# A change to a kernel

A Trainium2 kernel in raw Bass. Each change is traced through the code before it is run; then its result is given, and at the end why.

## The inputs

From the reference program:

~~~python
D_MODEL = 1024
BATCH = 1
SEQ = 512
DEPTH = 1
N_HEADS_A = 8
HEAD_DIM = 64
WIDTH_A = N_HEADS_A * HEAD_DIM
IDX_HEADS = 8
IDX_DIM = 64
TOPK_MAX = 256
N_HEADS_B = 8
WIDTH_B = N_HEADS_B * HEAD_DIM
N_BUCKETS = 32
MAX_DISTANCE = 128
PEER_HEADS = 8
N_KEYS = 128
N_EXPERTS = N_KEYS * N_KEYS
PEER_QDIM = 256
PEER_HALF = PEER_QDIM // 2
PEER_TOPK = 16
Q_BLOCK = 128
TOK_CHUNK = 128
EPS = 1e-6
IN_SPLIT_SIZES = (WIDTH_A, WIDTH_A, WIDTH_A,
                  IDX_HEADS * IDX_DIM, IDX_DIM, IDX_HEADS,
                  WIDTH_B, WIDTH_B, WIDTH_B,
                  D_MODEL, D_MODEL)
IN_WIDTH = 3 * WIDTH_A + IDX_HEADS * IDX_DIM + IDX_DIM + IDX_HEADS + 3 * WIDTH_B + 2 * D_MODEL
CHUNK = 64
N_META = 16
D_MIX = D_MODEL
D_ATTN = D_MIX // 2
N_HEADS = D_ATTN // HEAD_DIM
D_POOL = D_MIX - D_ATTN
POOL_WINDOWS = (2, 4, 8, 16)
N_POOL_GROUPS = len(POOL_WINDOWS)
POOL_GROUP_DIM = D_POOL // N_POOL_GROUPS
D_IN = 3 * D_ATTN + N_HEADS + D_POOL
def setup_inputs(seed=0):
    out = dict(first_inputs(seed))
    for name, value in second_inputs(seed + 1).items():
        if name != "x":
            out[name + "_2"] = value
    return out
def setup_inputs(seed=0):
    import zlib
    import numpy as np
    out = dict(_drawn_inputs(seed))
    spreads = {}
    factors = {'b_ada': 5.187,
     'norm1_g': 4.415,
     'norm2_g': 3.623,
     'rel_bias': 3.854,
     'q_norm_w_2': 6.209,
     'k_norm_w_2': 8.0}
    for name, (base, spread) in spreads.items():
        noise = np.random.default_rng([zlib.crc32(name.encode()), seed]).standard_normal(out[name].shape)
        drawn = base * np.exp(spread * noise) if base else spread * noise
        out[name] = __import__('jax').numpy.asarray(drawn.astype(out[name].dtype))
    for name, factor in factors.items():
        out[name] = (out[name] * factor).astype(out[name].dtype)
    return out
~~~

## The kernel

This version passes the check below. Parts that the changes do not touch are left out, as marked.

~~~python
import concourse.bass as bass
from concourse import mybir
from contextlib import ExitStack, contextmanager
P = 128
D = 1024
KT = D // P
T = 512
TT = T // P
META = 16
L2 = META + T
NH, DH = 8, 64
HP = NH // 2
TOPK = 128
BUCKETS = 32
REL = T + P - 1
PH, NK, PK = 8, 128, 16
ADA = 6 * D // P
FF = 2816 // P
EPS = 1e-6
GATED, TAKEN = -1e30, -3e38
SLOTS = 4
G, GS = 2, 4
GROUPS = PK // G
BEST_AFTER = 2
IDX_SCALE = 64 ** -0.5 * 8 ** -0.5
B_ADA, G1, G2, GF, N1, N2, QN, PS, BF = 0, 48, 56, 64, 72, 80, 88, 90, 94
SMALL = 96
S_QK, S_KI, S_WI, S_V, S_GATE = 0, 20, 21, 22, 30
S_PROJ, S_OUT, S_WQ = 46, 54, 62
S_IN2, S_V2, S_FG, S_POOL, S_OUT2, S_UP, S_DOWN = 78, 90, 94, 95, 96, 104, 148
TILES = 172
SQ0, MS = [0, 8, 16, 24, 40], [0, 1, 2, 3, 12]
class Signal:
    CREDIT = 4
    def __init__(self, sem):
        self.sem = sem
    def ready(self, n):
        return n + 1 + self.CREDIT
    def free(self, n, depth):
        return n + 1 + self.CREDIT - depth
class Steps:
    def __init__(self, eng, sem):
        self.eng, self.sem, self.n, self.shift = eng, sem, 0, 0
    def __call__(self, instruction):
        instruction.then_inc(self.sem, 1)
        self.n += 1
    def wait(self):
        self.eng.wait_ge(self.sem, self.shift + self.n)
    @contextmanager
    def loop(self, count, per):
        with self.eng.Fori(0, count) as i:
            base, shift = self.n, self.shift
            self.shift = shift + i * per
            yield i
            assert self.n - base == per, (self.n - base, per)
        self.n, self.shift = base + per * count, shift
def program(nc, xT, metaT, cond, w_ada, small, onehot, rel_bias, w_stream, sub_keys, experts, outT):
    f32, u32 = mybir.dt.float32, mybir.dt.uint32
    ALU, ACT, AX = mybir.AluOpType, mybir.ActivationFunctionType, mybir.AxisListType.X
    rel_dram = nc.dram_tensor("rel_rows", (NH, REL + 1), f32, kind="Internal").ap()
    ctx = ExitStack()
    with ctx:
        def sb(name, shape, dtype=f32):
            return ctx.enter_context(nc.sbuf_tensor(name, shape, dtype))
        def sem(name):
            return ctx.enter_context(nc.semaphore(name))
        x = sb("x", [P, KT, L2])
        hn = sb("hn", [P, KT, L2])
        ring = sb("ring", [P, SLOTS, D])
        vec = sb("vec", [P, SMALL])
        mod = sb("mod", [P, ADA])
# ... lines 72 to 82 left out
        col = sb("col", [P, 16])
        rel_sb = sb("rel_sb", [BUCKETS, NH])
        ARENA = 36300
        arena = sb("arena", [P, ARENA])
        used = [0]
        def take(*shape):
            n = 1
            for s in shape:
                n *= s
            a = arena[:, used[0]:used[0] + n]
            used[0] += n
            assert used[0] <= ARENA, used[0]
            if len(shape) == 2:
                a = a.rearrange("p (a b) -> p a b", b=shape[1])
            if len(shape) == 3:
                a = a.rearrange("p (a b c) -> p a b c", b=shape[1], c=shape[2])
            return a
        qk = take(20, T)
        QI, KA, QA, KB, QB = 0, 4, 8, 12, 16
# ... lines 102 to 104 left out
        gates = take(16, T)
# ... lines 106 to 111 left out
        logit = [take(T) for _ in range(2)]
# ... lines 113 to 175 left out
        psum = ctx.enter_context(nc.psum_tensor("psum", [P, 8 * 512], f32))
        def bank(b, width=512, start=0):
            return psum[:, b * 512 + start:b * 512 + start + width]
        def seam(b, width=L2):
            return psum[:, (b + 1) * 512 - META:(b + 1) * 512 - META + width]
# ... lines 181 to 187 left out
        ada_ready = [sem(f"ada_ready{i}") for i in range(SLOTS)]
# ... lines 189 to 192 left out
        def signal(engine, name):
            s = Signal(sem(name))
            signals[engine].append(s)
            return s
        tile_done = signal("pe", "tile_done")
# ... lines 198 to 205 left out
        dense_dve = signal("dve", "dense_dve")
        dense_act = signal("act", "dense_act")
        rel_done = signal("pe", "rel_done")
        rel_copied = signal("dve", "rel_copied")
        idx_done = signal("pe", "idx_done")
        relu_done = signal("act", "relu_done")
# ... lines 212 to 229 left out
        a_done = signal("act", "a_done")
        yb_done = signal("pe", "yb_done")
        yb_taken = signal("dve", "yb_taken")
        key_done = signal("pe", "key_done")
        key_taken = signal("act", "key_taken")
        htok_done = signal("pe", "htok_done")
        htok_taken = signal("act", "htok_taken")
# ... lines 237 to 260 left out
        def start(eng, name):
            for s in signals[name]:
                eng.sem_inc(s.sem, Signal.CREDIT)
        def tell(eng, steps, s):
            steps.wait()
            eng.sem_inc(s.sem, 1)
        block = ctx.enter_context(nc.Block())
        @block.sync
        def _(sp_eng):
            eng = sp_eng
            eng.dma_start(x[:, :, META:], xT.rearrange("(k p) t -> p k t", p=P)).then_inc(x_loaded, 16)
            eng.dma_start(vec[:], small).then_inc(vec_loaded, 16)
            for j in range(SLOTS):
                eng.dma_start(ring[:, j, :], w_stream[j]).then_inc(ring_ready[j], 16)
            eng.dma_start(x[:, :, 0:META], metaT.rearrange("(k p) t -> p k t", p=P))\
               .then_inc(meta_loaded, 16)
            with eng.Fori(0, TILES // SLOTS - 1) as q:
                for j in range(SLOTS):
                    eng.wait_ge(tile_done.sem, tile_done.ready(q * SLOTS + j))
                    eng.dma_start(ring[:, j, :], w_stream[(q + 1) * SLOTS + j]).then_inc(ring_ready[j], 16)
            for m in range(KT):
                eng.wait_ge(o_ready.sem, o_ready.ready(m))
                eng.dma_start(outT[m * P:(m + 1) * P, :], outb[:, m, :]).then_inc(out_stored, 16)
            eng.wait_ge(out_stored, 16 * KT)
        @block.tensor
        def _(pe):
            mm = nc.tensor.matmul
            start(pe, "pe")
            def tile(t0, j, q=0, per=0):
                n = t0 + j
                pe.wait_ge(ring_ready[n % SLOTS], 16 * (n // SLOTS + 1) + q * (16 * per // SLOTS))
                return ring[:, n % SLOTS, :].rearrange("p (k m) -> p k m", m=P)
            def norm(c, with_meta):
                for k in range(KT):
                    pe.wait_ge(sq_ready.sem, sq_ready.ready(SQ0[c] + k))
                    if k == 0 and c:
                        pe.wait_ge(ms_ready.sem, ms_ready.ready(MS[c] - 1))
                    if with_meta:
                        mm(seam(2, META), ones[:], sq[:, k % 2, 0:META], start=k == 0, stop=k == KT - 1)
                    mm(bank(3), ones[:], sq[:, k % 2, META:], start=k == 0, stop=k == KT - 1)\
                        .then_inc(sq_used.sem, 1)
            def dense(out, w, rhs):
                for k in range(w.shape[1]):
                    last = mm(out, w[:, k, :], rhs[:, k, :], start=k == 0, stop=k == w.shape[1] - 1)
                return last
# ... lines 306 to 314 left out
            with pe.Fori(0, 5) as q:
                for j in range(4):
                    w = tile(S_QK, j, q, 4)
                    pe.wait_ge(dense_dve.sem, dense_dve.free(q * 4 + j, 2))
                    dense(bank(j % 2), w, rhs).then_inc(tile_done.sem, 1)
            w = tile(S_KI, 0)
            pe.wait_ge(dense_dve.sem, dense_dve.free(20, 2))
            dense(bank(0), w, rhs).then_inc(tile_done.sem, 1)
            w = tile(S_WI, 0)
            pe.wait_ge(dense_dve.sem, dense_dve.free(21, 2))
            for i in range(TT):
                for k in range(KT):
                    last = mm(bank(1, NH, i * NH), hn[:, k, META + i * P:META + (i + 1) * P], w[:, k, 0:NH],
                              start=k == 0, stop=k == KT - 1)
            last.then_inc(tile_done.sem, 1)
            with pe.Fori(0, 2) as q:
                for j in range(4):
                    w = tile(S_V, j, q, 4)
                    pe.wait_ge(dense_dve.sem, dense_dve.free(22 + q * 4 + j, 2))
                    for i in range(TT):
                        for k in range(KT):
                            last = mm(bank(j % 2, P, i * P), hn[:, k, META + i * P:META + (i + 1) * P],
                                      w[:, k, :], start=k == 0, stop=k == KT - 1)
                    last.then_inc(tile_done.sem, 1)
            pe.wait_ge(dense_dve.sem, dense_dve.ready(29))
            with pe.Fori(0, 4) as q:
                for j in range(4):
                    w = tile(S_GATE, j, q, 4)
                    pe.wait_ge(dense_act.sem, dense_act.free(q * 4 + j, 2))
                    dense(bank(j % 2), w, rhs).then_inc(tile_done.sem, 1)
            n = 0
            for i in range(1, TT):
                for h in range(NH):
                    pe.wait_ge(relu_done.sem, relu_done.free(n, 2))
                    r = slice(64 * (h % 2), 64 * (h % 2) + 64)
                    mm(bank(4 + n % 2, P * (i + 1)), qk[r, QI + h // 2, i * P:(i + 1) * P],
                       ki[r, 0:P * (i + 1)], start=True, stop=True).then_inc(idx_done.sem, 1)
                    n += 1
            units = [(e, i) for e in range(2) for i in range(TT)]
            U = len(units)
            pe.wait_ge(relu_done.sem, relu_done.ready(23))
            with pe.Fori(0, HP) as q:
                pe.wait_ge(staged.sem, staged.ready(q))
                for u in range(U + 1):
# ... lines 359 to 361 left out
                        pe.wait_ge(s_taken.sem, s_taken.free(q * U + u, 2))
                        mm(bank(2 + u % 2, P * (i + 1)), stage[0][r, i * P:(i + 1) * P],
                           stage[1][r, 0:P * (i + 1)], start=True, stop=True).then_inc(s_done.sem, 1)
                    if u >= 1:
                        w = u - 1
                        e, i = units[w]
                        pe.wait_ge(p_done.sem, p_done.ready(q * U + w))
# ... lines 369 to 404 left out
                                  stage_v[:, i, 64 * e:64 * e + 64], az[i], start=i == 0, stop=i == TT - 1)
                    last.then_inc(yb_done.sem, 1)
            pe.wait_ge(yb_taken.sem, yb_taken.ready(HP - 1))
            pe.wait_ge(dense_act.sem, dense_act.ready(15))
            with pe.Fori(0, 2) as q:
                for j in range(4):
                    w = tile(S_PROJ, j, q, 4)
                    pe.wait_ge(dense_dve.sem, dense_dve.free(30 + q * 4 + j, 2))
                    dense(bank(2 * (j % 2)), w[:, 0:4, :], y[:, 0:4, :])
                    dense(bank(2 * (j % 2) + 1), w[:, 4:8, :], y[:, 4:8, :]).then_inc(tile_done.sem, 1)
            pe.wait_ge(dense_dve.sem, dense_dve.ready(37))
            with pe.Fori(0, 2) as q:
                for j in range(4):
                    w = tile(S_OUT, j, q, 4)
                    pe.wait_ge(dense_dve.sem, dense_dve.free(38 + q * 4 + j, 2))
                    dense(bank(j % 2), w, gates[:, 0:KT, :]).then_inc(tile_done.sem, 1)
            norm(1, False)
            pe.wait_ge(hn_ready.sem, hn_ready.ready(1))
# ... lines 423 to 429 left out
            with pe.Fori(0, 4) as q:
                for j in range(4):
                    w = tile(S_WQ, j, q, 4)
                    pe.wait_ge(dense_act.sem, dense_act.free(16 + q * 4 + j, 2))
                    dense(bank(j % 2), w, rhs).then_inc(tile_done.sem, 1)
                    pe.wait_ge(dense_act.sem, dense_act.ready(16 + q * 4 + j))
                    pe.wait_ge(key_taken.sem, key_taken.free(q * 4 + j, 2))
                    for i in range(TT):
                        last = mm(bank(2 + j % 2, P, i * P), qh[j % 2][:, i * P:(i + 1) * P],
                                  keys[:, q * 4 + j, :], start=True, stop=True)
                    last.then_inc(key_done.sem, 1)
            def v_rows(n, g, first, last_one):
                s = g % GS
                pe.wait_ge(diag_done.sem, diag_done.ready(n + g))
                for c in range(G):
                    for a in range(2):
                        last = mm(bank(2 + a), diag[:, s, c * P:(c + 1) * P], rows[:, s, c, D + a * 512:D + (a + 1) * 512],
                                  start=first and c == 0, stop=last_one and c == G - 1)
                last.then_inc(rows_used.sem, 1)
# ... lines 449 to 466 left out
            with pe.Fori(0, 3) as q:
                for j in range(4):
                    w = tile(S_IN2, j, q, 4)
                    pe.wait_ge(dense_dve.sem, dense_dve.free(46 + q * 4 + j, 2))
                    dense(seam(4 + 2 * (j % 2), META), w, meta)
                    dense(bank(5 + 2 * (j % 2)), w, rhs).then_inc(tile_done.sem, 1)
            pe.wait_ge(dense_dve.sem, dense_dve.ready(57))
            for j in range(4):
                w = tile(S_V2, j)
                pe.wait_ge(dense_dve.sem, dense_dve.free(58 + j, 2))
                for k in range(KT):
                    mm(bank(4 + j % 2, P)[0:META, :], hn[:, k, 0:META], w[:, k, :], start=k == 0, stop=k == KT - 1)
                for i in range(TT):
# ... lines 480 to 540 left out
            for g in range(4):
                last = mm(bank(2 + g), w[:, g, :], pooled[:, g, :], start=True, stop=True)
            last.then_inc(tile_done.sem, 1)
            pe.wait_ge(dense_dve.sem, dense_dve.ready(62))
            with pe.Fori(0, 2) as q:
                for j in range(4):
                    w = tile(S_OUT2, j, q, 4)
                    pe.wait_ge(dense_dve.sem, dense_dve.free(63 + q * 4 + j, 2))
                    dense(bank(j % 2), w, mix).then_inc(tile_done.sem, 1)
            norm(4, False)
            pe.wait_ge(hn_ready.sem, hn_ready.ready(4))
            with pe.Fori(0, FF // 2) as q:
                for j in range(4):
                    w = tile(S_UP, j, q, 4)
                    if j % 2 == 0:
                        pe.wait_ge(dense_dve.sem, dense_dve.free(71 + q * 2 + j // 2, 2))
                    dense(bank(j), w, rhs).then_inc(tile_done.sem, 1)
            pe.wait_ge(dense_dve.sem, dense_dve.ready(71 + FF - 1))
            with pe.Fori(0, 2) as q:
                for m in range(4):
                    pe.wait_ge(o_ready.sem, o_ready.free(q * 4 + m, 2))
# ... lines 562 to 568 left out
        def _(act):
            op = nc.scalar.activation
            start(act, "act")
            steps = Steps(act, own["act"])
            def hold():
                act.sem_inc(held["act"], 1)
            act.dma_start(cvec[:], cond.to_broadcast([P, D])).then_inc(cond_loaded, 16)
# ... lines 576 to 579 left out
            def norm(c, first):
                for k in range(KT):
                    act.wait_ge(sq_used.sem, sq_used.free(SQ0[c] + k, 2))
                    op(sq[:, k % 2, first:], x[:, k, first:], ACT.Square).then_inc(sq_ready.sem, 1)
                act.wait_ge(ms_ready.sem, ms_ready.ready(MS[c]))
                op(rstd[:, first:], rstd[:, first:], ACT.Sqrt).then_inc(root_ready.sem, 1)
            act.wait_ge(x_loaded, 16)
            norm(0, META)
            with act.Fori(0, 4) as q:
                for j in range(4):
                    act.wait_ge(tile_done.sem, tile_done.ready(S_GATE + q * 4 + j))
                    hold()
                    op(gates[:, q * 4 + j, :], bank(j % 2), ACT.Sigmoid).then_inc(dense_act.sem, 1)
            act.wait_ge(rel_stored, 16)
            n = 0
            for i in range(1, TT):
# ... lines 596 to 598 left out
                    op(relu[n % 2][:, 0:P * (i + 1)], bank(4 + n % 2, P * (i + 1)), ACT.Relu)\
                        .then_inc(relu_done.sem, 1)
                    n += 1
            units = [(e, i) for e in range(2) for i in range(TT)]
            U = len(units)
            def softmax_pair(base, lg, width, copy):
                for u in range(U + 1):
                    if u < U:
                        w = width(units[u][1])
                        act.wait_ge(s_taken.sem, s_taken.ready(base + u))
                        op(lg[u % 2][:, 0:w], lg[u % 2][:, 0:w], ACT.Exp, bias=col[:, 2 + u % 2:3 + u % 2],
                           accum_out=col[:, 4 + u % 2:5 + u % 2]).then_inc(exp_done.sem, 1)
                    if u >= 1:
                        act.wait_ge(t_done.sem, t_done.ready(base + u - 1))
                        act.wait_ge(pv_done.sem, pv_done.free(base + u - 1, 2))
                        copy(u - 1, units[u - 1][1])
            def copy_a(u, i):
                op(probT[u % 2][:, 0:i + 1, :], bank(4 + u % 2, P * (i + 1)).rearrange("p (a b) -> p a b", b=P),
                   ACT.Copy).then_inc(t_taken.sem, 1)
            with act.Fori(0, HP) as q:
                softmax_pair(q * U, logit, lambda i: P * (i + 1), copy_a)
            with steps.loop(HP, 16) as q:
                for e in range(2):
                    act.wait_ge(yb_done.sem, yb_done.free(q * 2 + e, 1))
# ... lines 623 to 632 left out
                    for n, i in enumerate(reversed(range(TT))):
                        act.wait_ge(u_done.sem, u_done.ready(item + n))
                        op(az[i], us_all[n][:, 0:T - i * P], ACT.Exp).then_inc(a_done.sem, 1)
            act.wait_ge(x_ready.sem, x_ready.ready(0))
            norm(1, META)
            for n in range(TT):
                act.wait_ge(htok_done.sem, htok_done.ready(n))
                op(h_tok[:, n, :], psum[:, (4 + 2 * (n % 2)) * 512:(6 + 2 * (n % 2)) * 512], ACT.Copy)\
                    .then_inc(htok_taken.sem, 1)
            with act.Fori(0, 4) as q:
                for j in range(4):
                    act.wait_ge(tile_done.sem, tile_done.ready(S_WQ + q * 4 + j))
                    act.wait_ge(key_done.sem, key_done.free(q * 4 + j, 2))
                    op(qh[j % 2][:], bank(j % 2), ACT.Copy).then_inc(dense_act.sem, 1)
                    act.wait_ge(key_done.sem, key_done.ready(q * 4 + j))
                    hold()
                    op(sc[:, :, q * 4 + j, :], bank(2 + j % 2).rearrange("p (a b) -> p a b", b=P), ACT.Copy)\
                        .then_inc(key_taken.sem, 1)
            def best_weights(n):
                act.wait_ge(best_done.sem, best_done.ready(n))
                op(best[:], best[:], ACT.Exp, bias=col[:, 8:9], accum_out=col[:, 9:10])\
                    .then_inc(best_exp.sem, 1)
            def diagonals(n, g):
                s = g % GS
                act.wait_ge(coef_done.sem, coef_done.ready(n + g))
                for c in range(G):
                    ins = op(diag[:, s, c * P:(c + 1) * P], ident[:], ACT.Copy, scale=coef[:, s, c:c + 1])
                    if c == G - 1:
                        steps.wait()
                        ins.then_inc(diag_done.sem, 1)
                    else:
                        steps(ins)
            def gelus(n, best_n=None):
                for g in range(GROUPS):
                    act.wait_ge(pre_done.sem, pre_done.ready(n + g))
                    op(pre[:, g % GS, :], pre[:, g % GS, :], ACT.Gelu).then_inc(gelu_done.sem, 1)
                    diagonals(n, g)
                    if g == BEST_AFTER and best_n is not None:
                        best_weights(best_n)
            def sum_out(j):
                act.wait_ge(rows_used.sem, rows_used.ready(j * (PH * GROUPS) + (PH * GROUPS - 1)))
                act.wait_ge(f_done.sem, f_done.free(j, 1))
                op(acc[:], psum[:, 2 * 512:4 * 512], ACT.Copy).then_inc(acc_done.sem, 1)
            with act.Fori(0, PH) as h:
                best_weights(h)
# ... lines 678 to 688 left out
            act.wait_ge(meta_loaded, 16)
            norm(3, 0)
            for n in range(8):
                act.wait_ge(dense_dve.sem, dense_dve.ready(46 + n))
                act.wait_ge(sq_used.sem, sq_used.free(4 * KT + n, 2))
                op(sq[:, n % 2, :], big[:, n, :], ACT.Square).then_inc(sq_ready.sem, 1)
                act.wait_ge(ms_ready.sem, ms_ready.ready(4 + n))
# ... lines 696 to 700 left out
            for h in range(NH):
                act.wait_ge(cumr_done.sem, cumr_done.ready(h))
                op(cum_row[:, h, :], seam(4), ACT.Copy, scale=-1.0).then_inc(cumr_taken.sem, 1)
            def copy_2(u, i):
                steps(op(probT2[u % 2][:, TT, :], bank(0, P, (u % 2) * P), ACT.Copy))
                steps(op(probT2[u % 2][:, 0:i + 1, :],
                         bank(6 + u % 2, P * (i + 1)).rearrange("p (a b) -> p a b", b=P), ACT.Copy))
                steps.wait()
                act.sem_inc(t_taken.sem, 1)
# ... lines 710 to 713 left out
            with act.Fori(0, FF // 2) as q:
                for j in range(2):
                    act.wait_ge(tile_done.sem, tile_done.ready(S_UP + q * 4 + 2 * j))
                    act.wait_ge(dense_dve.sem, dense_dve.free(71 + q * 2 + j, 2))
                    op(silu[j][:], bank(2 * j), ACT.Silu).then_inc(up_silu.sem, 1)
        @block.gpsimd
        def _(pool):
# ... lines 721 to 773 left out
            def gathers(n, h):
                for g in range(GROUPS):
                    s = g % GS
                    pool.wait_ge(rows_used.sem, rows_used.free(n + g, GS))
                    pool.sem_inc(held["pool"], 1)
                    steps(nc.gpsimd.tensor_copy(eslot[:, s, :], eidx[:, 0, bass.ds(h * PK + g * G, G)]))
                    steps.wait()
                    pool.sem_inc(held["pool"], 1)
                    for c in range(G):
                        nc.gpsimd.indirect_dma_start(
                            rows[:, s, c, :], None, experts,
                            bass.IndirectOffsetOnAxis(ap=eslot[:, s, c:c + 1], axis=0)).then_inc(rows_ready[s], 16)
            with steps.loop(TT, PH * GROUPS) as j:
                pool.wait_ge(idx_ready.sem, idx_ready.ready(j))
# ... lines 788 to 791 left out
        def _(dve):
            V = nc.vector
            start(dve, "dve")
            steps = Steps(dve, own["dve"])
            def hold():
                dve.sem_inc(held["dve"], 1)
            def sync():
                steps.wait()
                hold()
            def stt(out, a, s, b, op0, op1):
                return V.scalar_tensor_tensor(out=out, in0=a, scalar=s, in1=b, op0=op0, op1=op1)
            def ttr(out, a, b, op0, op1, accum):
                return V.tensor_tensor_reduce(out=out, in0=a, in1=b, scale=1.0,
                                              scalar=0.0 if op1 == ALU.add else TAKEN,
                                              op0=op0, op1=op1, accum_out=accum)
            def ada_tiles(q, js, n0):
                for j in js:
                    dve.wait_ge(ada_ready[j], 16 * (n0 // SLOTS + 1) + q * 16)
                    sync()
                    steps(ttr(junk_ada, ada[:, j, :],
                              cvec[:], ALU.mult, ALU.add, col[:, j:j + 1]))
                    steps.wait()
                    dve.sem_inc(ada_used.sem, 1)
            def ada_store(q, n0):
                sync()
                steps(V.tensor_tensor(mod[:, bass.ds(q * SLOTS + n0, SLOTS)], col[:, 0:SLOTS],
                                      vec[:, bass.ds(q * SLOTS + (B_ADA + n0), SLOTS)], ALU.add))
            dve.wait_ge(rel_done.sem, rel_done.ready(0))
            steps(V.tensor_copy(rel_row, bank(4, REL)[0:NH, :]))
            tell(dve, steps, rel_copied)
# ... lines 822 to 828 left out
            steps.wait()
            def norm(c, first, gain, shift=None, dst=hn):
                dve.wait_ge(sq_used.sem, sq_used.ready(SQ0[c] + KT - 1))
                sums = seam(2) if first == 0 else bank(3)
                steps(V.tensor_scalar(rstd[:, first:], sums, 1.0 / D, EPS, ALU.mult, ALU.add))
                tell(dve, steps, ms_ready)
                dve.wait_ge(root_ready.sem, root_ready.ready(MS[c]))
                steps(V.reciprocal(rstd[:, first:], rstd[:, first:]))
                steps.wait()
                for k in range(KT):
                    steps(stt(dst[:, k, first:], x[:, k, first:], gain[:, k:k + 1], rstd[:, first:],
                              ALU.mult, ALU.mult))
                if shift is not None:
                    steps.wait()
                    for k in range(KT):
                        steps(V.tensor_scalar(dst[:, k, first:], dst[:, k, first:], shift[:, k:k + 1], None, ALU.add))
                tell(dve, steps, hn_ready)
            norm(0, META, gain1, mod[:, 0:KT])
            with steps.loop(5, 4 + SLOTS + 1) as q:
                for j in range(4):
                    dve.wait_ge(tile_done.sem, tile_done.ready(S_QK + q * 4 + j))
                    steps(V.tensor_scalar(qk[:, q * 4 + j, :], bank(j % 2), 1.0, None, ALU.mult))
                    tell(dve, steps, dense_dve)
                    ada_tiles(q, [j], 16)
                ada_store(q, 16)
            dve.wait_ge(tile_done.sem, tile_done.ready(S_KI))
            steps(V.tensor_copy(ki[:], bank(0)))
            tell(dve, steps, dense_dve)
            dve.wait_ge(tile_done.sem, tile_done.ready(S_WI))
            steps(V.tensor_copy(wi[:], bank(1, TT * NH).rearrange("p (a b) -> p a b", b=NH)))
            tell(dve, steps, dense_dve)
            with steps.loop(2, 4 + SLOTS + 1) as q:
                for j in range(4):
                    dve.wait_ge(tile_done.sem, tile_done.ready(S_V + q * 4 + j))
                    steps(V.tensor_scalar(v[:, :, bass.ds((q * 4 + j) * P, P)],
                                          bank(j % 2).rearrange("p (a b) -> p a b", b=P), 1.0, None, ALU.mult))
                    tell(dve, steps, dense_dve)
                    ada_tiles(q, [j], 36)
                ada_store(q, 36)
            ada_tiles(0, range(SLOTS), 44)
            ada_store(0, 44)
            steps(V.tensor_scalar(qk[:, QB:QB + 4, :], qk[:, QB:QB + 4, :], 0.125, None, ALU.mult))
            steps.wait()
            steps(stt(gain2[:], mod[:, 32:40], 1.0, vec[:, G2:G2 + KT], ALU.add, ALU.mult))
# ... lines 873 to 896 left out
            U = len(units)
            def finish_unit(base, u, lg, w):
                dve.wait_ge(exp_done.sem, exp_done.ready(base + u))
                steps(V.reciprocal(col[:, 6 + u % 2:7 + u % 2], col[:, 4 + u % 2:5 + u % 2]))
                steps.wait()
                steps(V.tensor_scalar(lg[u % 2][:, 0:w], lg[u % 2][:, 0:w], col[:, 6 + u % 2:7 + u % 2],
                                      None, ALU.mult))
                tell(dve, steps, p_done)
            dve.wait_ge(bias_loaded, 16)
            steps(V.tensor_copy(bias[:], y[:, :, ::-1]))
            with steps.loop(HP, 3 + 5 * U + 1) as q:
                dve.wait_ge(s_done.sem, s_done.free(q * U, 1))
# ... lines 909 to 954 left out
            with steps.loop(2, 4 * 3) as q:
                for j in range(4):
                    m = q * 4 + j
                    b = 2 * (j % 2)
                    dve.wait_ge(tile_done.sem, tile_done.ready(S_PROJ + m))
                    steps(V.tensor_tensor(gates[:, m, :], gates[:, m, :], bank(b), ALU.mult))
                    steps(V.tensor_tensor(gates[:, m + 8, :], gates[:, m + 8, :], bank(b + 1), ALU.mult))
                    steps.wait()
# ... lines 963 to 973 left out
            def bc(a, dims, axis):
                return a.unsqueeze(axis).to_broadcast(dims)
# ... lines 976 to 1034 left out
            CHOOSE = 1 + 2 + 4 + 2 + 3 + 2 + 3 + 1 + 1 + 2 + 1 + 6 + 1 + 1 + 1
            junks = [hn[:].rearrange("p a b -> p (a b)")[:, c * D:(c + 1) * D] for c in range(G)]
            def dots(n, slot_count, g):
                s = g % GS
                dve.wait_ge(rows_ready[s], slot_count)
                sync()
                for c in range(G):
                    steps(ttr(junks[c], rows[:, s, c, 0:D], h_cur[:], ALU.mult, ALU.add, pre[:, s, c:c + 1]))
                tell(dve, steps, pre_done)
            def weights(n, h, g):
                s = g % GS
                dve.wait_ge(gelu_done.sem, gelu_done.ready(n))
                hold()
                steps(V.tensor_tensor(coef[:, s, :], pre[:, s, :], wgt[:, 0, bass.ds(h * PK + g * G, G)], ALU.mult))
                tell(dve, steps, coef_done)
            GROUP = G + 1
            def experts_of_head(j, h, also_next):
                base = j * (PH * GROUPS) + h * GROUPS
                parts = choose(j + 1, h, j * PH + h + PH) if also_next else iter(())
                for g in range(GROUPS):
                    dots(base + g, j * (PH * GROUPS // GS * 16 * G) + h * (GROUPS // GS * 16 * G)
                         + (g // GS + 1) * 16 * G, g)
                    weights(base + g, h, g)
                    next(parts, None)
            def begin_tile(j):
                sync()
                steps(V.tensor_copy(eidx[:, 0, :], eidx[:, 1, :]))
                steps(V.tensor_copy(wgt[:, 0, :], wgt[:, 1, :]))
                steps(V.tensor_copy(h_cur[:], h_tok[:, j, :]))
                tell(dve, steps, idx_ready)
            def tile_of_tokens(j, also_next):
                with steps.loop(PH, GROUPS * GROUP + (CHOOSE if also_next else 0)) as h:
                    experts_of_head(j, h, also_next)
                if also_next:
                    begin_tile(j + 1)
                dve.wait_ge(f_done.sem, f_done.ready(j))
                hold()
                for k in range(KT):
                    xs = x[:, k, bass.ds(j * P + META, P)]
                    steps(stt(xs, bank(4, P, k * P), mod[:, 40 + k:41 + k], xs, ALU.mult, ALU.add))
# ... lines 1075 to 1190 left out
def tiles(w):
    k, m = w.shape
    return w.reshape(k // P, P, m // P, P).transpose(2, 1, 0, 3).reshape(m // P, P, k)
def columns(vector):
    return vector.reshape(-1, P).T
def kernel(**inputs):
# ... lines 1197 to 1207 left out
    gate, up = tiles(a["w_gate_2"][0]), tiles(a["w_up_2"][0])
# ... lines 1209 to 1214 left out
        tiles(pad(wi, P)), tiles(np.concatenate([va, vb, ga, gb], axis=1)), tiles(both),
# ... lines 1216 to 1225 left out
        np.zeros((P, 1), w_in.dtype)], axis=1)
# ... lines 1227 to 1240 left out
    args = [nc.dram_tensor(n, v.shape, mybir.dt.from_np(v.dtype), kind="ExternalInput").ap()
            for n, v in arrays.items()]
    out = nc.dram_tensor("outT", (D, T), mybir.dt.float32, kind="ExternalOutput").ap()
# ... lines 1244 to 1247 left out
~~~

## The check

Each version is built for the chip and then run in the instruction-level simulator with its race detector on. The run must end, and the outputs must be finite and agree with the reference within bounds. A version can fail by a data race, a semaphore race, a deadlock, NaN or inf, wrong values, a read of memory that it has not written, or a refusal by the build. The simulator fills memory that was never written with NaN and refuses most reads of bytes that still belong to an earlier tile.

## Change 1, to the kernel above

~~~diff
--- before.py
+++ after.py
@@ -29,6 +29,8 @@
 S_PROJ, S_OUT, S_WQ = 46, 54, 62
 S_IN2, S_V2, S_FG, S_POOL, S_OUT2, S_UP, S_DOWN = 78, 90, 94, 95, 96, 104, 148
 TILES = 172
+V_QK, V_KI, V_WI, V_PROJ, V_OUT, V_IN2, V_V2, V_POOL, V_OUT2, V_UP = 0, 20, 21, 22, 30, 38, 50, 54, 55, 63
+A_V, A_GATE, A_WQ = 0, 8, 24
 SQ0, MS = [0, 8, 16, 24, 40], [0, 1, 2, 3, 12]
 class Signal:
     CREDIT = 4
@@ -230,6 +232,7 @@
         a_done = signal("act", "a_done")
         yb_done = signal("pe", "yb_done")
         yb_taken = signal("dve", "yb_taken")
+        gates_done = signal("act", "gates_done")
         key_done = signal("pe", "key_done")
         key_taken = signal("act", "key_taken")
         htok_done = signal("pe", "htok_done")
@@ -318,30 +321,15 @@
                     pe.wait_ge(dense_dve.sem, dense_dve.free(q * 4 + j, 2))
                     dense(bank(j % 2), w, rhs).then_inc(tile_done.sem, 1)
             w = tile(S_KI, 0)
-            pe.wait_ge(dense_dve.sem, dense_dve.free(20, 2))
+            pe.wait_ge(dense_dve.sem, dense_dve.free(V_KI, 2))
             dense(bank(0), w, rhs).then_inc(tile_done.sem, 1)
             w = tile(S_WI, 0)
-            pe.wait_ge(dense_dve.sem, dense_dve.free(21, 2))
+            pe.wait_ge(dense_dve.sem, dense_dve.free(V_WI, 2))
             for i in range(TT):
                 for k in range(KT):
                     last = mm(bank(1, NH, i * NH), hn[:, k, META + i * P:META + (i + 1) * P], w[:, k, 0:NH],
                               start=k == 0, stop=k == KT - 1)
             last.then_inc(tile_done.sem, 1)
-            with pe.Fori(0, 2) as q:
-                for j in range(4):
-                    w = tile(S_V, j, q, 4)
-                    pe.wait_ge(dense_dve.sem, dense_dve.free(22 + q * 4 + j, 2))
-                    for i in range(TT):
-                        for k in range(KT):
-                            last = mm(bank(j % 2, P, i * P), hn[:, k, META + i * P:META + (i + 1) * P],
-                                      w[:, k, :], start=k == 0, stop=k == KT - 1)
-                    last.then_inc(tile_done.sem, 1)
-            pe.wait_ge(dense_dve.sem, dense_dve.ready(29))
-            with pe.Fori(0, 4) as q:
-                for j in range(4):
-                    w = tile(S_GATE, j, q, 4)
-                    pe.wait_ge(dense_act.sem, dense_act.free(q * 4 + j, 2))
-                    dense(bank(j % 2), w, rhs).then_inc(tile_done.sem, 1)
             n = 0
             for i in range(1, TT):
                 for h in range(NH):
@@ -350,6 +338,16 @@
                     mm(bank(4 + n % 2, P * (i + 1)), qk[r, QI + h // 2, i * P:(i + 1) * P],
                        ki[r, 0:P * (i + 1)], start=True, stop=True).then_inc(idx_done.sem, 1)
                     n += 1
+            pe.wait_ge(dense_dve.sem, dense_dve.ready(V_WI))
+            with pe.Fori(0, 2) as q:
+                for j in range(4):
+                    w = tile(S_V, j, q, 4)
+                    pe.wait_ge(dense_act.sem, dense_act.free(A_V + q * 4 + j, 2))
+                    for i in range(TT):
+                        for k in range(KT):
+                            last = mm(bank(j % 2, P, i * P), hn[:, k, META + i * P:META + (i + 1) * P],
+                                      w[:, k, :], start=k == 0, stop=k == KT - 1)
+                    last.then_inc(tile_done.sem, 1)
             units = [(e, i) for e in range(2) for i in range(TT)]
             U = len(units)
             pe.wait_ge(relu_done.sem, relu_done.ready(23))
@@ -362,6 +360,10 @@
                         pe.wait_ge(s_taken.sem, s_taken.free(q * U + u, 2))
                         mm(bank(2 + u % 2, P * (i + 1)), stage[0][r, i * P:(i + 1) * P],
                            stage[1][r, 0:P * (i + 1)], start=True, stop=True).then_inc(s_done.sem, 1)
+                    if u % 2 == 1:
+                        w = tile(S_GATE, u // 2, q, 4)
+                        pe.wait_ge(dense_act.sem, dense_act.free(A_GATE + q * 4 + u // 2, 2))
+                        dense(bank(u // 2 % 2), w, rhs).then_inc(tile_done.sem, 1)
                     if u >= 1:
                         w = u - 1
                         e, i = units[w]
@@ -405,18 +407,18 @@
                                   stage_v[:, i, 64 * e:64 * e + 64], az[i], start=i == 0, stop=i == TT - 1)
                     last.then_inc(yb_done.sem, 1)
             pe.wait_ge(yb_taken.sem, yb_taken.ready(HP - 1))
-            pe.wait_ge(dense_act.sem, dense_act.ready(15))
+            pe.wait_ge(dense_act.sem, dense_act.ready(A_WQ - 1))
             with pe.Fori(0, 2) as q:
                 for j in range(4):
                     w = tile(S_PROJ, j, q, 4)
-                    pe.wait_ge(dense_dve.sem, dense_dve.free(30 + q * 4 + j, 2))
+                    pe.wait_ge(dense_dve.sem, dense_dve.free(V_PROJ + q * 4 + j, 2))
                     dense(bank(2 * (j % 2)), w[:, 0:4, :], y[:, 0:4, :])
                     dense(bank(2 * (j % 2) + 1), w[:, 4:8, :], y[:, 4:8, :]).then_inc(tile_done.sem, 1)
-            pe.wait_ge(dense_dve.sem, dense_dve.ready(37))
+            pe.wait_ge(dense_dve.sem, dense_dve.ready(V_OUT - 1))
             with pe.Fori(0, 2) as q:
                 for j in range(4):
                     w = tile(S_OUT, j, q, 4)
-                    pe.wait_ge(dense_dve.sem, dense_dve.free(38 + q * 4 + j, 2))
+                    pe.wait_ge(dense_dve.sem, dense_dve.free(V_OUT + q * 4 + j, 2))
                     dense(bank(j % 2), w, gates[:, 0:KT, :]).then_inc(tile_done.sem, 1)
             norm(1, False)
             pe.wait_ge(hn_ready.sem, hn_ready.ready(1))
@@ -430,9 +432,9 @@
             with pe.Fori(0, 4) as q:
                 for j in range(4):
                     w = tile(S_WQ, j, q, 4)
-                    pe.wait_ge(dense_act.sem, dense_act.free(16 + q * 4 + j, 2))
+                    pe.wait_ge(dense_act.sem, dense_act.free(A_WQ + q * 4 + j, 2))
                     dense(bank(j % 2), w, rhs).then_inc(tile_done.sem, 1)
-                    pe.wait_ge(dense_act.sem, dense_act.ready(16 + q * 4 + j))
+                    pe.wait_ge(dense_act.sem, dense_act.ready(A_WQ + q * 4 + j))
                     pe.wait_ge(key_taken.sem, key_taken.free(q * 4 + j, 2))
                     for i in range(TT):
                         last = mm(bank(2 + j % 2, P, i * P), qh[j % 2][:, i * P:(i + 1) * P],
@@ -467,13 +469,13 @@
             with pe.Fori(0, 3) as q:
                 for j in range(4):
                     w = tile(S_IN2, j, q, 4)
-                    pe.wait_ge(dense_dve.sem, dense_dve.free(46 + q * 4 + j, 2))
+                    pe.wait_ge(dense_dve.sem, dense_dve.free(V_IN2 + q * 4 + j, 2))
                     dense(seam(4 + 2 * (j % 2), META), w, meta)
                     dense(bank(5 + 2 * (j % 2)), w, rhs).then_inc(tile_done.sem, 1)
-            pe.wait_ge(dense_dve.sem, dense_dve.ready(57))
+            pe.wait_ge(dense_dve.sem, dense_dve.ready(V_V2 - 1))
             for j in range(4):
                 w = tile(S_V2, j)
-                pe.wait_ge(dense_dve.sem, dense_dve.free(58 + j, 2))
+                pe.wait_ge(dense_dve.sem, dense_dve.free(V_V2 + j, 2))
                 for k in range(KT):
                     mm(bank(4 + j % 2, P)[0:META, :], hn[:, k, 0:META], w[:, k, :], start=k == 0, stop=k == KT - 1)
                 for i in range(TT):
@@ -541,11 +543,11 @@
             for g in range(4):
                 last = mm(bank(2 + g), w[:, g, :], pooled[:, g, :], start=True, stop=True)
             last.then_inc(tile_done.sem, 1)
-            pe.wait_ge(dense_dve.sem, dense_dve.ready(62))
+            pe.wait_ge(dense_dve.sem, dense_dve.ready(V_POOL))
             with pe.Fori(0, 2) as q:
                 for j in range(4):
                     w = tile(S_OUT2, j, q, 4)
-                    pe.wait_ge(dense_dve.sem, dense_dve.free(63 + q * 4 + j, 2))
+                    pe.wait_ge(dense_dve.sem, dense_dve.free(V_OUT2 + q * 4 + j, 2))
                     dense(bank(j % 2), w, mix).then_inc(tile_done.sem, 1)
             norm(4, False)
             pe.wait_ge(hn_ready.sem, hn_ready.ready(4))
@@ -553,9 +555,9 @@
                 for j in range(4):
                     w = tile(S_UP, j, q, 4)
                     if j % 2 == 0:
-                        pe.wait_ge(dense_dve.sem, dense_dve.free(71 + q * 2 + j // 2, 2))
+                        pe.wait_ge(dense_dve.sem, dense_dve.free(V_UP + q * 2 + j // 2, 2))
                     dense(bank(j), w, rhs).then_inc(tile_done.sem, 1)
-            pe.wait_ge(dense_dve.sem, dense_dve.ready(71 + FF - 1))
+            pe.wait_ge(dense_dve.sem, dense_dve.ready(V_UP + FF - 1))
             with pe.Fori(0, 2) as q:
                 for m in range(4):
                     pe.wait_ge(o_ready.sem, o_ready.free(q * 4 + m, 2))
@@ -585,11 +587,6 @@
                 op(rstd[:, first:], rstd[:, first:], ACT.Sqrt).then_inc(root_ready.sem, 1)
             act.wait_ge(x_loaded, 16)
             norm(0, META)
-            with act.Fori(0, 4) as q:
-                for j in range(4):
-                    act.wait_ge(tile_done.sem, tile_done.ready(S_GATE + q * 4 + j))
-                    hold()
-                    op(gates[:, q * 4 + j, :], bank(j % 2), ACT.Sigmoid).then_inc(dense_act.sem, 1)
             act.wait_ge(rel_stored, 16)
             n = 0
             for i in range(1, TT):
@@ -599,15 +596,27 @@
                     op(relu[n % 2][:, 0:P * (i + 1)], bank(4 + n % 2, P * (i + 1)), ACT.Relu)\
                         .then_inc(relu_done.sem, 1)
                     n += 1
+            with act.Fori(0, 2) as q:
+                for j in range(4):
+                    act.wait_ge(tile_done.sem, tile_done.ready(S_V + q * 4 + j))
+                    hold()
+                    op(v[:, :, bass.ds((q * 4 + j) * P, P)], bank(j % 2).rearrange("p (a b) -> p a b", b=P),
+                       ACT.Copy).then_inc(dense_act.sem, 1)
             units = [(e, i) for e in range(2) for i in range(TT)]
             U = len(units)
-            def softmax_pair(base, lg, width, copy):
+            def gate(q, j):
+                act.wait_ge(tile_done.sem, tile_done.ready(S_GATE + q * 4 + j))
+                hold()
+                op(gates[:, q * 4 + j, :], bank(j % 2), ACT.Copy).then_inc(dense_act.sem, 1)
+            def softmax_pair(base, lg, width, copy, between=None):
                 for u in range(U + 1):
                     if u < U:
                         w = width(units[u][1])
                         act.wait_ge(s_taken.sem, s_taken.ready(base + u))
                         op(lg[u % 2][:, 0:w], lg[u % 2][:, 0:w], ACT.Exp, bias=col[:, 2 + u % 2:3 + u % 2],
                            accum_out=col[:, 4 + u % 2:5 + u % 2]).then_inc(exp_done.sem, 1)
+                    if between and u % 2 == 1:
+                        between(u // 2)
                     if u >= 1:
                         act.wait_ge(t_done.sem, t_done.ready(base + u - 1))
                         act.wait_ge(pv_done.sem, pv_done.free(base + u - 1, 2))
@@ -616,7 +625,7 @@
                 op(probT[u % 2][:, 0:i + 1, :], bank(4 + u % 2, P * (i + 1)).rearrange("p (a b) -> p a b", b=P),
                    ACT.Copy).then_inc(t_taken.sem, 1)
             with act.Fori(0, HP) as q:
-                softmax_pair(q * U, logit, lambda i: P * (i + 1), copy_a)
+                softmax_pair(q * U, logit, lambda i: P * (i + 1), copy_a, lambda j: gate(q, j))
             with steps.loop(HP, 16) as q:
                 for e in range(2):
                     act.wait_ge(yb_done.sem, yb_done.free(q * 2 + e, 1))
@@ -633,6 +642,8 @@
                     for n, i in enumerate(reversed(range(TT))):
                         act.wait_ge(u_done.sem, u_done.ready(item + n))
                         op(az[i], us_all[n][:, 0:T - i * P], ACT.Exp).then_inc(a_done.sem, 1)
+            for m in (0, 8, 4, 12):
+                op(gates[:, m:m + 4, :], gates[:, m:m + 4, :], ACT.Sigmoid).then_inc(gates_done.sem, 1)
             act.wait_ge(x_ready.sem, x_ready.ready(0))
             norm(1, META)
             for n in range(TT):
@@ -689,7 +700,7 @@
             act.wait_ge(meta_loaded, 16)
             norm(3, 0)
             for n in range(8):
-                act.wait_ge(dense_dve.sem, dense_dve.ready(46 + n))
+                act.wait_ge(dense_dve.sem, dense_dve.ready(V_IN2 + n))
                 act.wait_ge(sq_used.sem, sq_used.free(4 * KT + n, 2))
                 op(sq[:, n % 2, :], big[:, n, :], ACT.Square).then_inc(sq_ready.sem, 1)
                 act.wait_ge(ms_ready.sem, ms_ready.ready(4 + n))
@@ -714,7 +725,7 @@
             with act.Fori(0, FF // 2) as q:
                 for j in range(2):
                     act.wait_ge(tile_done.sem, tile_done.ready(S_UP + q * 4 + 2 * j))
-                    act.wait_ge(dense_dve.sem, dense_dve.free(71 + q * 2 + j, 2))
+                    act.wait_ge(dense_dve.sem, dense_dve.free(V_UP + q * 2 + j, 2))
                     op(silu[j][:], bank(2 * j), ACT.Silu).then_inc(up_silu.sem, 1)
         @block.gpsimd
         def _(pool):
@@ -804,18 +815,18 @@
                 return V.tensor_tensor_reduce(out=out, in0=a, in1=b, scale=1.0,
                                               scalar=0.0 if op1 == ALU.add else TAKEN,
                                               op0=op0, op1=op1, accum_out=accum)
-            def ada_tiles(q, js, n0):
+            def ada_tiles(q, js, n0, per=SLOTS):
                 for j in js:
-                    dve.wait_ge(ada_ready[j], 16 * (n0 // SLOTS + 1) + q * 16)
+                    dve.wait_ge(ada_ready[j], 16 * (n0 // SLOTS + 1) + q * (16 * per // SLOTS))
                     sync()
                     steps(ttr(junk_ada, ada[:, j, :],
                               cvec[:], ALU.mult, ALU.add, col[:, j:j + 1]))
                     steps.wait()
                     dve.sem_inc(ada_used.sem, 1)
-            def ada_store(q, n0):
-                sync()
-                steps(V.tensor_tensor(mod[:, bass.ds(q * SLOTS + n0, SLOTS)], col[:, 0:SLOTS],
-                                      vec[:, bass.ds(q * SLOTS + (B_ADA + n0), SLOTS)], ALU.add))
+            def ada_store(q, n0, per=SLOTS):
+                sync()
+                steps(V.tensor_tensor(mod[:, bass.ds(q * per + n0, SLOTS)], col[:, 0:SLOTS],
+                                      vec[:, bass.ds(q * per + (B_ADA + n0), SLOTS)], ALU.add))
             dve.wait_ge(rel_done.sem, rel_done.ready(0))
             steps(V.tensor_copy(rel_row, bank(4, REL)[0:NH, :]))
             tell(dve, steps, rel_copied)
@@ -844,29 +855,24 @@
                         steps(V.tensor_scalar(dst[:, k, first:], dst[:, k, first:], shift[:, k:k + 1], None, ALU.add))
                 tell(dve, steps, hn_ready)
             norm(0, META, gain1, mod[:, 0:KT])
-            with steps.loop(5, 4 + SLOTS + 1) as q:
-                for j in range(4):
-                    dve.wait_ge(tile_done.sem, tile_done.ready(S_QK + q * 4 + j))
-                    steps(V.tensor_scalar(qk[:, q * 4 + j, :], bank(j % 2), 1.0, None, ALU.mult))
-                    tell(dve, steps, dense_dve)
-                    ada_tiles(q, [j], 16)
-                ada_store(q, 16)
+            def qk_out(q, j):
+                dve.wait_ge(tile_done.sem, tile_done.ready(S_QK + q * 4 + j))
+                steps(V.tensor_scalar(qk[:, q * 4 + j, :], bank(j % 2), 1.0, None, ALU.mult))
+                tell(dve, steps, dense_dve)
+            with steps.loop(4, 4 + 2 * (SLOTS + 1)) as q:
+                for half_q in range(2):
+                    for j in range(2):
+                        qk_out(q, 2 * half_q + j)
+                        ada_tiles(q, [2 * j, 2 * j + 1], 16 + 4 * half_q, 8)
+                    ada_store(q, 16 + 4 * half_q, 8)
+            for j in range(4):
+                qk_out(4, j)
             dve.wait_ge(tile_done.sem, tile_done.ready(S_KI))
             steps(V.tensor_copy(ki[:], bank(0)))
             tell(dve, steps, dense_dve)
             dve.wait_ge(tile_done.sem, tile_done.ready(S_WI))
             steps(V.tensor_copy(wi[:], bank(1, TT * NH).rearrange("p (a b) -> p a b", b=NH)))
             tell(dve, steps, dense_dve)
-            with steps.loop(2, 4 + SLOTS + 1) as q:
-                for j in range(4):
-                    dve.wait_ge(tile_done.sem, tile_done.ready(S_V + q * 4 + j))
-                    steps(V.tensor_scalar(v[:, :, bass.ds((q * 4 + j) * P, P)],
-                                          bank(j % 2).rearrange("p (a b) -> p a b", b=P), 1.0, None, ALU.mult))
-                    tell(dve, steps, dense_dve)
-                    ada_tiles(q, [j], 36)
-                ada_store(q, 36)
-            ada_tiles(0, range(SLOTS), 44)
-            ada_store(0, 44)
             steps(V.tensor_scalar(qk[:, QB:QB + 4, :], qk[:, QB:QB + 4, :], 0.125, None, ALU.mult))
             steps.wait()
             steps(stt(gain2[:], mod[:, 32:40], 1.0, vec[:, G2:G2 + KT], ALU.add, ALU.mult))
@@ -902,6 +908,7 @@
                 steps(V.tensor_scalar(lg[u % 2][:, 0:w], lg[u % 2][:, 0:w], col[:, 6 + u % 2:7 + u % 2],
                                       None, ALU.mult))
                 tell(dve, steps, p_done)
+            dve.wait_ge(dense_act.sem, dense_act.ready(A_GATE - 1))
             dve.wait_ge(bias_loaded, 16)
             steps(V.tensor_copy(bias[:], y[:, :, ::-1]))
             with steps.loop(HP, 3 + 5 * U + 1) as q:
@@ -956,6 +963,7 @@
                 for j in range(4):
                     m = q * 4 + j
                     b = 2 * (j % 2)
+                    dve.wait_ge(gates_done.sem, gates_done.ready(q * 2 + 1))
                     dve.wait_ge(tile_done.sem, tile_done.ready(S_PROJ + m))
                     steps(V.tensor_tensor(gates[:, m, :], gates[:, m, :], bank(b), ALU.mult))
                     steps(V.tensor_tensor(gates[:, m + 8, :], gates[:, m + 8, :], bank(b + 1), ALU.mult))
~~~

### Trace

1. The diff, hunk by hunk.
 - Constants: `V_*` renumber `dense_dve`, `A_*` renumber `dense_act`.
 - New ACT signal `gates_done`.
 - PE: the V and gate loops leave their place between WI and the index matmuls. V goes after the index matmuls (banks 0/1, `dense_act`), behind a new wait `dense_dve.ready(V_WI)`.
 - PE: gate tiles enter the attention loop at odd `u`, banks 0/1.
 - PE: later waits use the new names.
 - ACT: the sigmoid loop goes. Copies of V follow the relus, `gate` copies go into `softmax_pair`, and four in-place Sigmoids on `gates` come after the B attention.
 - DVE: `ada_tiles`/`ada_store` gain `per`. The QK loop becomes 4 trips of 14 steps plus 4 static outputs. The V loop and the last ada tiles go.
 - DVE: new waits on `dense_act.ready(A_GATE - 1)` and `gates_done`.

2. Numbering of `dense_dve`. QK takes 0-19, KI 20, WI 21; V's eight items leave, so PROJ is 22-29, OUT 30-37, IN2 38-49, V2 50-53, POOL 54, OUT2 55-62, UP from 63. Each old literal from 30 on falls by 8 (30→22, 46→38, 62→54, 71→63). `dense_act`: V 0-7, gates 8-23, WQ from 24; old 16 becomes 24. These agree.

3. Ring order. Does PE still consume tiles in stream order? QK 0-19, 20, 21, V 22-29, gates 30-45, PROJ 46. In the attention loop U = 8, so odd `u` is 1, 3, 5, 7: four tiles per trip, `HP` = 4 trips, 16 tiles. `tile(S_GATE, 0, q, 4)` has n = 30, slot 2, wait 16·8 + 16q; the first load of slot 2 is n = 2, and n = 30 is its eighth. Correct.

4. DVE ada. Per trip: each half has 2 QK outputs, 4 `ttr` and 1 store, so 7; two halves give 14 = `4 + 2 * (SLOTS + 1)`. Columns: n0 = 16 + 4·half plus 8q, so q = 0 stores 16-19 and 20-23, q = 3 stores 40-43 and 44-47. Waits: n0 = 16 gives 80 + 32q, n0 = 20 gives 96 + 32q, the fifth and sixth loads of each slot at q = 0. The last is 192 = 16·12, for 48 tiles over 4 slots. `sync()` before each `ttr` orders the reuse of `col`. `gain2` reads `mod[32:40]` after `steps.wait()`. Closed.

5. QK banks. `qk_out(q, 2*half_q+j)` reads bank j, and the PE wrote bank (2·half+j)%2 = j. For q = 4 the static outputs write `qk` 16-19. Closed.

6. The index matmuls now come straight after WI. What orders their reads? They read `qk[r, QI + h // 2, ...]` and `ki[r, 0:P * (i + 1)]`. `ki` is written only by DVE: `steps(V.tensor_copy(ki[:], bank(0)))`, then `tell(dve, steps, dense_dve)`, which is item 20.
 - Value that proves item 20: `ready(20)` = 20 + 1 + 4 = 25.
 - Last PE wait on `dense_dve` before the index loop: `free(V_WI, 2)` = 21 + 1 + 4 - 2 = 24, which is `ready(19)`. That covers all of `qk`, including QI 0-3, but not `ki`.
 - Index n = 0 waits `relu_done.free(0, 2)` = 3, and n = 1 waits 4. ACT's `start` has already put 4 there, so these waits prove no work.
 - The `dense_dve.ready(V_WI)` wait (26), which would cover `ki`, comes after the loop. In the earlier version `dense_dve.ready(29)` stood before the gates, hence before the index loop; it was removed with that block.
 
7. Can anything else order that read? `tile(S_WI, 0)` waits on a DMA semaphore of the ring, which depends on `tile_done` of item 17, not on DVE. The 32 WI matmuls between KI and the index matmuls give the DVE some time, but time is not a wait: the Trainium skill's overview says the engines run in parallel and synchronise only through semaphores. The index loop is printed whole, so no wait is hidden inside it. So PE reads `ki` at n = 0 (columns 0:256, partitions 0-63) and n = 1 (partitions 64-127) with nothing after the DVE copy. For n = 2 the wait is 5, a relu of item 0, and that relu depends on idx item 0; no printed line ties it to DVE's copy either.

8. Bank reuse for V. V tile 0 writes bank 0 (KI) and tile 1 bank 1 (WI); `ready(V_WI)` just before covers both DVE reads. `free(A_V, 2)` = 3 passes by credit, and tile 2 waits 5, ACT's first copy. Closed. Index banks 4/5 were last used by the relative rows, whose DVE copy precedes the QK outputs already waited on. Closed.

9. Who supplies `v` before attention? ACT copies it, and DVE waits `dense_act.ready(A_GATE - 1)` = 7 + 5 = 12, all eight, before the attention loop. PV matmuls behind `p_done` inherit it. Pool's lines and staging are left out, so any reader of `v` there cannot be judged.

10. Attention loop deadlock? At u = 1 PE issues scores for u = 1, then gate 0, then waits `p_done` of unit 0. ACT does exp 0, then exp 1 (DVE's `s_taken` from scores already issued), then gate 0, whose tile PE issued before any `p_done` wait of that turn. Gate j waits for gate j-2 only. No cycle. Any other user of banks 0/1 or writer of `hn` in that loop would lie in left-out lines.

11. In-place Sigmoid. PROJ at q = 0 reads `gates` m = 0-3 and 8-11 and waits `gates_done.ready(1)`, after the ops at 0 and 8; q = 1 waits `ready(3)`. Correct. The Sigmoid at m = 12 reads gates 14 and 15, the last two ACT copies (items 22, 23). No printed PE wait or ACT wait proves gate 15 complete before it; gates up to 13 are proved through PE's `free(..., 2)` and `tile_done`. ACT is in order, but the Trainium skill's VectorE page records a stale ScalarE accumulator output in a same-engine read. Many ACT instructions lie between, some left out, so this stays a possible second fault.

12. Weighing. Numbering, ring order, ada columns and step counts hold. The index matmuls' read of `ki` is unordered on every schedule against DVE's write: PE holds 24 where 25 is needed. It comes first in program order, before the Sigmoid question. If the copy were late, the read would also meet unwritten bytes, but the race is present however the timing falls. The forecast is a data race on `ki` between PE and DVE.

Verdict before the run: it fails with a data race (chance of passing: 5 in 100).

### Result

The version failed with a data race.

~~~text
RaceCondition: Single-core race (core 0)
READ(arena) without proper synchronization with prior op WRITE(arena) which is DVE instruction #149, but this READ is only synchronized with DVE instructions through #148.
Prior Instruction I-3738 : DVE TensorCopy wait:S[tile_done]>=25 out=[dt.float32@arena_set+10240:[[36300, 128], [1, 512]]] in=[dt.float32@psum_set:[[4096, 128], [1, 512]]]  update:S[dve_step]++1
Current Instruction I-272 :  PE Matmult wait:S[relu_done]>=3 out=[dt.float32@psum_set+2048:[[4096, 128], [1, 256]]] in=[dt.float32@arena_set+10240:[[36300, 64], [1, 256]], dt.float32@arena_set+128:[[36300, 64], [1, 128]]] start_tensor_calc=True stop_tensor_calc=True tile_size=(64, 128) tile_position=(0, 0)  update:S[idx_done]++1
~~~

## Trying a fix

Step 6 found this fault. I-3738 is DVE #149, item 20's copy into `ki` at offset 10240; I-272 is index matmul 0, whose `relu_done` >= 3 is credit. DVE ordering reaches #148 only. Moving `ready(V_WI)` ahead of the loop supplies it. Step 11's Sigmoids get their missing wait too.

~~~diff
--- before.py
+++ after.py
@@ -331,4 +331,5 @@
                               start=k == 0, stop=k == KT - 1)
             last.then_inc(tile_done.sem, 1)
+            pe.wait_ge(dense_dve.sem, dense_dve.ready(V_WI))
             n = 0
             for i in range(1, TT):
@@ -339,5 +340,4 @@
                        ki[r, 0:P * (i + 1)], start=True, stop=True).then_inc(idx_done.sem, 1)
                     n += 1
-            pe.wait_ge(dense_dve.sem, dense_dve.ready(V_WI))
             with pe.Fori(0, 2) as q:
                 for j in range(4):
@@ -643,4 +643,5 @@
                         act.wait_ge(u_done.sem, u_done.ready(item + n))
                         op(az[i], us_all[n][:, 0:T - i * P], ACT.Exp).then_inc(a_done.sem, 1)
+            act.wait_ge(dense_act.sem, dense_act.ready(A_WQ - 1))
             for m in (0, 8, 4, 12):
                 op(gates[:, m:m + 4, :], gates[:, m:m + 4, :], ACT.Sigmoid).then_inc(gates_done.sem, 1)
~~~

The wait for 26 now precedes every index matmul and covers `ki` as well as banks 0 and 1. DVE can reach item 21 because PE has already issued the WI tile. The Sigmoid wait for 28 counts only earlier ACT copies, so neither wait makes a cycle, and no count changes. The remaining risk is a hidden fault in left-out lines: a reader of `v`, a writer of `hn`, or a user of banks 0 and 1. Chance of passing: 72 in 100.

The patched version passed the check.

The run confirms that the version passes in the simulator; it was not run on a chip. The moved wait cures the fault with more order than needed: `ready(V_KI)` at the same place would do for `ki`, with `ready(V_WI)` left before V's loop, where V's second tile overwrites the bank that the `wi` copy reads. As patched, the index matmuls also wait for the `wi` copy, which they do not read. Step 11 called the Sigmoid fault possible, so "missing wait" is unproven. "counts only earlier ACT copies" is false: 28 is 24 copies plus 4 of credit.

## Why change 1 failed

The deciding rule is in the Trainium skill's overview: engines run in parallel and only semaphores order them, so a read of an operand that another engine writes needs a wait, direct or through a third engine, that proves that write. In the earlier kernel V's loop stood between, with `dense_dve.free(22, 2)` = 25 on its first trip, then `dense_dve.ready(29)`; both covered `ki`. A chip could read stale `ki`; whether the 32 WI matmuls usually hide the copy was not measured.

The trace in hindsight. Step 6 decided it, and step 7 rightly found nothing else that orders the read. Step 10's "Gate j waits for gate j-2 only" is loose: the first two gates wait on ACT's V copies 6 and 7 (`dense_act.free(8, 2)` = 11 for the first), which come earlier and close no cycle. Step 7's "not on DVE" is loose too: tile 17 itself waited on `dense_dve.free(17, 2)` = 20, which proves DVE's item 15, still short of item 20.

Step 11's possible second fault, the Sigmoid reading gates 14 and 15, is not settled by these two runs: the first run stopped at `ki`, and the patched version carries a wait for it. Steps 9 and 10 left readers of `v`, users of banks 0/1 and writers of `hn` to unprinted lines; the patched version's pass shows no failure from them in the check.

To carry over. When a block is moved out from between a producer's copy and a consumer on another engine, recompute the highest item the remaining waits prove, directly or through other engines, with free slots and starting credit included, and compare it with the item that writes each operand.
